# A change to a kernel

A Trainium2 kernel in Tile. Each change is traced through the code before it is run; then its result is given, and at the end why.

## The inputs

From the reference program:

~~~python
D_MODEL = 1024
BATCH = 1
SEQ = 1024
DEPTH = 1
CHUNK = 64
D_POOL = D_MODEL // 2
POOL_WINDOWS = (2, 4, 8, 16)
POOL_GROUPS = len(POOL_WINDOWS)
POOL_GC = D_POOL // POOL_GROUPS
D_MLSTM = D_MODEL // 2
N_HEADS = 4
HEAD_DIM = D_MLSTM // N_HEADS
CONV_K = 4
N_GROUPS = 4
EXPERTS_PER_GROUP = 8
N_EXPERTS = N_GROUPS * EXPERTS_PER_GROUP
TOP_K = 2
D_EXPERT = D_MODEL // 2
MOE_BLOCK = 128
EPS = 1e-6
SPLIT_SIZES = (D_POOL, D_MLSTM, D_MLSTM, D_MLSTM, D_MLSTM, N_HEADS, N_HEADS, D_MODEL, D_MODEL)
N_IN = sum(SPLIT_SIZES)
kernel_name = "hybrid_pool_mlstm_hmoe_block"
_drawn_inputs = setup_inputs
def setup_inputs(seed: int = 0) -> dict:
    key = jax.random.key(seed)
    ks = jax.random.split(key, 24)
    nrm = jax.random.normal
    f32 = jnp.float32
    x = nrm(ks[0], (BATCH, SEQ, D_MODEL), f32)
    g_mix = 1.0 + 0.1 * nrm(ks[1], (DEPTH, D_MODEL), f32)
    w_in = nrm(ks[2], (DEPTH, D_MODEL, N_IN), f32) * D_MODEL ** -0.5
    b_i = 0.1 * nrm(ks[3], (DEPTH, N_HEADS), f32)
    b_f = jnp.linspace(3.0, 6.0, N_HEADS, dtype=f32)[None] + 0.1 * nrm(ks[4], (DEPTH, N_HEADS), f32)
    b_if = jnp.concatenate([b_i, b_f], axis=-1)
    conv_q = nrm(ks[5], (DEPTH, CONV_K, D_MLSTM), f32) * CONV_K ** -0.5
    conv_k = nrm(ks[6], (DEPTH, CONV_K, D_MLSTM), f32) * CONV_K ** -0.5
    g_head = 1.0 + 0.1 * nrm(ks[7], (DEPTH, D_MLSTM), f32)
    w_pool = nrm(ks[8], (DEPTH, POOL_GROUPS, POOL_GC, POOL_GC), f32) * POOL_GC ** -0.5
    pool_scale = 1.0 + 0.1 * nrm(ks[9], (DEPTH, D_POOL), f32)
    w_br_a = nrm(ks[10], (DEPTH, D_POOL, D_MODEL), f32) * D_POOL ** -0.5
    w_br_b = nrm(ks[11], (DEPTH, D_MLSTM, D_MODEL), f32) * D_MLSTM ** -0.5
    w_out = nrm(ks[12], (DEPTH, D_MODEL, D_MODEL), f32) * D_MODEL ** -0.5
    g_ffn = 1.0 + 0.1 * nrm(ks[13], (DEPTH, D_MODEL), f32)
    w_rg = nrm(ks[14], (DEPTH, D_MODEL, N_GROUPS), f32) * D_MODEL ** -0.5
    b_rg = 0.01 * nrm(ks[15], (DEPTH, N_GROUPS), f32)
    w_re = nrm(ks[16], (DEPTH, D_MODEL, N_EXPERTS), f32) * D_MODEL ** -0.5
    b_re = 0.01 * nrm(ks[17], (DEPTH, N_EXPERTS), f32)
    w_e_gate = nrm(ks[18], (DEPTH, N_EXPERTS, D_MODEL, D_EXPERT), f32) * D_MODEL ** -0.5
    w_e_up = nrm(ks[19], (DEPTH, N_EXPERTS, D_MODEL, D_EXPERT), f32) * D_MODEL ** -0.5
    w_e_down = nrm(ks[20], (DEPTH, N_EXPERTS, D_EXPERT, D_MODEL), f32) * D_EXPERT ** -0.5
    g_final = 1.0 + 0.1 * nrm(ks[21], (D_MODEL,), f32)
    return {"x": x, "g_mix": g_mix, "w_in": w_in, "b_if": b_if, "conv_q": conv_q,
            "conv_k": conv_k, "g_head": g_head, "w_pool": w_pool, "pool_scale": pool_scale,
            "w_br_a": w_br_a, "w_br_b": w_br_b, "w_out": w_out, "g_ffn": g_ffn,
            "w_rg": w_rg, "b_rg": b_rg, "w_re": w_re, "b_re": b_re, "w_e_gate": w_e_gate,
            "w_e_up": w_e_up, "w_e_down": w_e_down, "g_final": g_final}
def setup_inputs(seed=0):
    import zlib
    import numpy as np
    out = dict(_drawn_inputs(seed))
    spreads = {}
    factors = {'b_rg': 42.114, 'b_re': 6.237}
    for name, (base, spread) in spreads.items():
        noise = np.random.default_rng([zlib.crc32(name.encode()), seed]).standard_normal(out[name].shape)
        drawn = base * np.exp(spread * noise) if base else spread * noise
        out[name] = __import__('jax').numpy.asarray(drawn.astype(out[name].dtype))
    for name, factor in factors.items():
        out[name] = (out[name] * factor).astype(out[name].dtype)
    return out
~~~

## The kernel

This version passes the check below. Parts that the changes do not touch are left out, as marked.

~~~python
from collections import deque
from contextlib import ExitStack
import concourse.bass as bass
import concourse.tile as tile
from concourse import mybir
from concourse.bass import ds
from concourse.masks import make_identity
from concourse._compat import with_exitstack
F32 = mybir.dt.float32
F32R = mybir.dt.float32r
BF = mybir.dt.bfloat16
I32 = mybir.dt.int32
U32 = mybir.dt.uint32
AF = mybir.ActivationFunctionType
OP = mybir.AluOpType
AX = mybir.AxisListType
P = 128
S = 1024
D = 1024
KT = D // P
TT = S // P
HS = 512
TH = HS // P
# ... lines 24 to 26 left out
NE = 32
NG = 4
EG = 8
FE = 512
EPS = 1e-6
BIG = 65536.0
# ... lines 33 to 35 left out
def kernel_body(
    ctx: ExitStack, tc: tile.TileContext,
    x, g_mix, w_in, b_if, conv_q, conv_k, g_head, w_pool, pool_scale, w_br_a, w_br_b, w_out,
    g_ffn, w_rg, b_rg, w_re, b_re, w_gate, w_up, w_down, g_final, out,
):
    nc = tc.nc
    PSUM = bass.MemoryType.PSUM
    xf = x.rearrange("b s d -> (b s) d")
    of = out.rearrange("b s d -> (b s) d")
    w_in = w_in[0]
    w_br_a, w_br_b, w_out = w_br_a[0], w_br_b[0], w_out[0]
    w_gate, w_up, w_down = w_gate[0], w_up[0], w_down[0]
# ... lines 48 to 54 stand in the diff
        return bass.AP(tensor=row.tensor, offset=row.offset, ap=[[0, P], [1, n]])
    identf = cp.tile([P, P], F32, name="identf")
    iotaf = cp.tile([P, P], BF, name="iotaf")
    pcol = cp.tile([P, 2], F32, name="pcol")
    nov_i = pcol[0:1, 1:2].bitcast(I32)
    pcol = pcol[:, 0:1]
    gates = cp.tile([P, TT, 2], F32, name="gates")
    eids = cp.tile([P, TT, 2], F32, name="eids")
# ... lines 63 to 68 stand in the diff
    wp = dn.enter_context(tc.tile_pool(name="wp", bufs=2))
    bxs = ctx.enter_context(ExitStack())
    rp = ctx.enter_context(tc.tile_pool(name="rp", bufs=2, side="right"))
    b8 = ctx.enter_context(tc.tile_pool(name="b8", bufs=4, side="right"))
    bx = bxs.enter_context(tc.tile_pool(name="bx", bufs=6))
    pt = bxs.enter_context(tc.tile_pool(name="pt", bufs=1))
    phs = ctx.enter_context(ExitStack())
    ph = phs.enter_context(tc.tile_pool(name="ph", bufs=1, side="right"))
    pp = dn.enter_context(tc.tile_pool(name="pp", bufs=1, space=PSUM))
    st = {"tk": 0, "every": 4}
# ... lines 79 to 84 left out
    def t2(shape, dt, name):
        return pt.tile(shape, dt, name=name, tag="t2", bufs=6)
# ... lines 87 to 94 left out
    xr = [blk([P, 2, D], F32, f"xr{t}") for t in range(2)]
    xr = [xr[t // 2][:, t % 2, :] for t in range(TH)]
    gmixb = cd.tile([P, D], F32, name="gmixb", tag="gb", bufs=2)
# ... lines 98 to 102 left out
    nc.sync.dma_start(gmixb, bcast(g_mix[0], D))
# ... lines 104 to 108 left out
    epsc = cd.tile([P, 2], F32, name="epsc")
    nc.gpsimd.memset(epsc, EPS)
    nc.scalar.activation(epsc[:, 1:2], epsc[:, 0:1], AF.Sqrt)
    make_identity(nc, identf)
    jp = t2([P, P], I32, "jp")
    nc.gpsimd.iota(jp, pattern=[[1, P]], base=0, channel_multiplier=-1)
    maskn = ph.tile([P, P], BF, name="maskn")
    ustrict = cd.tile([P, P], BF, name="ustrict")
    onesb = cd.tile([P, P], BF, name="onesb")
# ... lines 118 to 123 stand in the diff
    chn = cd.tile([P, 44], F32, name="chn")
    chv = ph.tile([44, P], F32, name="chv")
    bi = ph.tile([H, 2], F32, name="bi")
    wr = cd.tile([P, KT, NG + NE], F32, name="wr")
    brb = cd.tile([P, NG + NE], F32, name="brb")
    def consts():
        nc.gpsimd.tensor_scalar(maskn, jp, 0.0, NEG, op0=OP.is_lt, op1=OP.mult)
# ... lines 131 to 136 stand in the diff
    def late_consts():
        for n, sr in ((0, conv_q), (1, conv_k)):
            nc.sync.dma_start(chv[16 * n:16 * n + 16], sr[0].rearrange("j (c p) -> (j c) p", p=P))
        nc.sync.dma_start(chv[32:36], pool_scale[0].rearrange("(c p) -> c p", p=P))
        nc.sync.dma_start(chv[36:44], g_ffn[0].rearrange("(c p) -> c p", p=P))
        nc.sync.dma_start(gheadb, bcast(g_head[0], DP))
        tpc = mps([P, 44], "tpc")
        nc.tensor.transpose(tpc, chv, identf[0:44, 0:44])
        nc.vector.tensor_scalar(chn[:, 0:32], tpc[:, 0:32], 0.5, None, op0=OP.mult)
        nc.vector.tensor_copy(chn[:, 32:44], tpc[:, 32:44])
    for n in range(2):
# ... lines 148 to 153 stand in the diff
        nc.vector.tensor_scalar(gheadb, gheadb, 0.5, None, op0=OP.mult)
    rst = ph.tile([H, P], F32, name="rst")
    nc.vector.memset(rst, 1.0)
    zhist = ph.tile([P, 8, 3], F32, name="zhist")
    nc.gpsimd.memset(zhist, 0.0)
    uhist = ph.tile([P, 4, 16], F32, name="uhist")
    nc.gpsimd.memset(uhist, 0.0)
    ifz = ph.tile([P, TH, 2, 32], F32, name="ifz")
# ... lines 162 to 164 left out
    ohr = cd.tile([P, TT, 2, P], BF, name="ohr")
    enc = cd.tile([P, TT, 2, 3, NE], BF, name="enc")
    nc.gpsimd.memset(enc, 0.0)
    tp1 = cd.tile([P, TT], F32, name="tp1")
    for t in range(TT):
        nc.gpsimd.memset(tp1[:, t:t + 1], float((t + 1) * P))
    prevsum = cd.tile([P, NE], BF, name="prevsum")
    nc.gpsimd.memset(prevsum, 0.0)
    def m2(shape, name):
        return ph.tile(shape, F32, name=name, tag="m2", bufs=5)
    def rsqrt(out_ap, v, shape, pool_name, fast=False, explog=False):
        y = sm.tile(shape, F32, name=pool_name + "y", tag="ny" + str(shape[1]))
        a = sm.tile(shape, F32, name=pool_name + "a", tag="na" + str(shape[1]))
        ti = sm.tile(shape, I32, name=pool_name + "i", tag="ni" + str(shape[1]))
        if fast:
            nc.scalar.activation(y, v, AF.Sqrt)
            nc.vector.reciprocal(y, y)
        elif explog:
            nc.scalar.activation(y, v, AF.Ln)
            nc.scalar.activation(y, y, AF.Exp, scale=-0.5)
        else:
            nc.vector.tensor_single_scalar(ti, v.bitcast(I32), 1, op=OP.logical_shift_right)
            nc.vector.tensor_scalar(y.bitcast(I32), ti, -1, 0x5F3759DF, op0=OP.mult, op1=OP.add)
# ... lines 188 to 192 left out
    def split(hi, lo, src, eng=nc.vector):
        nc.scalar.activation(hi, src, AF.Copy)
        eng.tensor_tensor(lo, src, hi.bitcast(F32), op=OP.subtract)
    def wpiece(src, shape, name, raw=None, eng=nc.vector):
        if raw is None:
            raw = wp.tile([P] + shape, F32, name=name + "r", tag="raw", bufs=3)
            nc.sync.dma_start(raw, src)
        hi = wp.tile([P] + shape, F32R, name=name + "h", tag="whi", bufs=2)
        lo = wp.tile([P] + shape, F32R, name=name + "l", tag="wlo", bufs=2)
        split(hi, lo, raw, eng)
# ... lines 203 to 207 left out
    def mm3(o, ah, al, bh, bl, first, last):
        nc.tensor.matmul(o, ah, bh, start=first, stop=False)
        nc.tensor.matmul(o, ah, bl, start=False, stop=False)
        nc.tensor.matmul(o, al, bh, start=False, stop=last)
    pieces, ahead = deque(), []
    def prime():
        if pieces and not ahead:
            f, *args = pieces.popleft()
            ahead.append(f(*args))
    def take():
        prime()
        p = ahead.pop()
        prime()
        return p
    queue = deque()
# ... lines 223 to 237 left out
    man = ctx.enter_context(ExitStack())
    man.enter_context(tc.manual_schedule(engines={mybir.EngineType.PE}))
    def p0(hf, t):
        g = hf * TH + t
        if t == 0:
            if hf:
                st["gmix"] = cd.tile([P, D], F32, name="gmixb1", tag="gb", bufs=2)
                nc.sync.dma_start(st["gmix"], bcast(g_mix[0], D))
            else:
                st["gmix"] = gmixb
            st["hh", hf] = [blx([P, 4, HS], F32R, f"hTh{hf}{i}") for i in range(2)]
            st["hl", hf] = [blx([P, 4, HS], F32R, f"hTl{hf}{i}") for i in range(2)]
        if hf == 0:
            xt = xr[t]
        else:
            xt = wp.tile([P, D], F32, name=f"x{g}", tag="raw", bufs=3)
            nc.sync.dma_start(xt, xf[g * P:(g + 1) * P])
        xn = t4(t, [P, D], f"xn{hf}")
        ss = sm.tile([P, 1], F32, name=f"ss{g}", tag="ss")
        nc.scalar.activation(xn, xt, AF.Square, accum_out=ss)
        rs = sm.tile([P, 1], F32, name=f"rs{g}", tag="rs")
        if hf:
            nc.vector.tensor_scalar(ss, ss, 1.0 / D, EPS, op0=OP.mult, op1=OP.add)
            rsqrt(rs, ss, [P, 1], f"n{g}")
        else:
            r0_ = sm.tile([P, 1], F32, name=f"r0{g}", tag="ny1")
            a0 = sm.tile([P, 1], F32, name=f"a0{g}", tag="na1")
            eng = nc.vector
            nc.scalar.activation(r0_, ss, AF.Sqrt, scale=1.0 / D, bias=epsc[:, 0:1])
            eng.tensor_scalar(ss, ss, -0.5 / D, -0.5 * EPS, op0=OP.mult, op1=OP.add)
            nc.vector.reciprocal(r0_, r0_)
            eng.scalar_tensor_tensor(a0, r0_, r0_, ss, op0=OP.mult, op1=OP.mult)
            eng.scalar_tensor_tensor(rs, a0, 1.5, r0_, op0=OP.add, op1=OP.mult)
        if hf == 0 and t == 3:
            xm = blk([P, D], F32, f"xm{g}")
            nc.gpsimd.tensor_tensor(xm, xt, st["gmix"], op=OP.mult)
            nc.scalar.activation(xn, xm, AF.Copy, scale=rs)
        else:
            nc.vector.scalar_tensor_tensor(xn, xt, rs, st["gmix"], op0=OP.mult, op1=OP.mult)
        st["xn", t] = xn
    def p0t(hf, t):
        g = hf * TH + t
        xn = st["xn", t]
        for i in range(2):
            tp = mps([P, 4, P], f"htp{g}{i}")
            for k in range(4):
                kk = 4 * i + k
                nc.tensor.transpose(tp[:, k, :], xn[:, kk * P:(kk + 1) * P], identf)
            split(st["hh", hf][i][:, :, t * P:(t + 1) * P], st["hl", hf][i][:, :, t * P:(t + 1) * P], tp)
    def half_pieces(hf):
        def v_piece(ch, kh):
            return wpiece(v_src(ch, kh), [4, 256 + 8 * ch], f"wv{hf}{ch}{kh}")
        def o_piece(kk):
            return wpiece(w_in[kk * 256:(kk + 1) * 256, C_O:C_O + DP].rearrange("(k p) c -> p k c", p=P), [2, DP], f"wo{hf}{kk}")
        pieces.extend((v_piece, ch, kh) for ch in range(1 - hf, 2) for kh in range(2))
        pieces.extend((wcol, w_in, C_Q + n * P, KT, f"wq{hf}{n}") for n in range(2 * H))
        pieces.extend((o_piece, kk) for kk in range(4))
        pieces.extend((wcol, w_in, C_U + g * P, KT, f"wu{hf}{g}") for g in (3, 2, 1, 0))
# ... lines 296 to 300 left out
        pieces.extend((wo_piece, hf, ch, kk) for ch in range(2) for kk in range(4))
    def zT(hf, o, piece, mid=()):
        wh, wl = piece
        hh, hl = st["hh", hf], st["hl", hf]
# ... lines 305 to 319 left out
    def if_chain(hf):
# ... lines 321 to 323 left out
        nc.scalar.activation(e_s, e_s, AF.Exp, scale=-1.0)
        nc.scalar.activation(e_s, e_s, AF.Ln, bias=1.0)
# ... lines 326 to 328 left out
        for c in range(TH):
            cs = slice(c * P, (c + 1) * P)
# ... lines 331 to 334 left out
        rows = ph.tile([P, HS], F32, name=f"rows{hf}", tag="rows")
# ... lines 336 to 344 left out
        for c in range(TH):
            if c % 2 == 0:
                yield
            cs = slice(c * P, (c + 1) * P)
# ... lines 349 to 354 left out
    def u_cols(hf):
        rows = st["rows"]
# ... lines 357 to 375 left out
    def u_qk(hf, n, h, mid=()):
# ... lines 377 to 380 left out
        zt = t2([P, HS + 3], F32, f"zt{hf}{n}{h}")
# ... lines 382 to 395 left out
    def u_v(hf, ch, lead=False):
# ... lines 397 to 400 left out
        hh, hl = st.get(("hh", hf)), st.get(("hl", hf))
# ... lines 402 to 407 left out
        def part(kh, t, piece):
            wh, wl = piece
# ... lines 410 to 415 left out
        if lead:
            pcs = []
            for t in range(TH):
# ... lines 419 to 423 left out
                if t == 0:
                    hh, hl = st["hh", hf], st["hl", hf]
# ... lines 426 to 433 left out
        else:
            for kh in range(2):
                piece = take()
# ... lines 437 to 445 left out
    def u_o(hf):
        go = st["go"] = blk([P, TH, DP], F32, f"go{hf}")
        hh, hl = st["hh", hf], st["hl", hf]
        o = [acc([P, DP], f"o{hf}{t}") for t in range(TH)]
        for kk in range(4):
            wh, wl = take()
# ... lines 452 to 465 left out
        nc.sync.dma_start(wgt, bass.AP(tensor=r.tensor, offset=r.offset + c * P, ap=[[0, P], [HS, H], [1, P]]))
# ... lines 467 to 471 left out
    def ml_s(hf, c):
        g = hf * TH + c
        cs = slice(c * P, (c + 1) * P)
# ... lines 475 to 481 left out
    def ml_k(hf, c):
        g = hf * TH + c
        cs = slice(c * P, (c + 1) * P)
# ... lines 485 to 491 left out
    def ml_n(hf, c, h2):
        g = hf * TH + c
        cs = slice(c * P, (c + 1) * P)
# ... lines 495 to 537 left out
        sb = ph.tile([P, H, 6], F32, name=f"st{g}", tag="st", bufs=2)
# ... lines 539 to 551 left out
        nc.vector.tensor_scalar(vr, vr, EPS, None, op0=OP.add)
# ... lines 553 to 561 left out
    def ml_c(hf, c):
        g = hf * TH + c
        cs = slice(c * P, (c + 1) * P)
# ... lines 565 to 605 left out
    def branch(o, piece, j, sh, sl):
        wh, wl = piece
# ... lines 608 to 612 left out
    def u_ga(hf, c):
# ... lines 614 to 616 left out
        zp = take()
        zT(hf, o, zp, [(1, (u_po, hf, 1)), (6, (u_po, hf, 0))] if c == 0 else ())
        th = t2([P, HS], F32, f"tga{hf}{c}")
        nc.scalar.activation(th, o, AF.Tanh, scale=0.5)
        if c % 2 == 0:
            st["bp"] = take()
        yo = acc([P, HS], f"ya{hf}{c}")
        branch(yo, st["bp"], c % 2, st["plh"], st["pll"])
        nc.vector.scalar_tensor_tensor(st["ma", c // 4][:, c % 4, :], th, 1.0, yo, op0=OP.add, op1=OP.mult)
    def u_gb(hf, c):
# ... lines 627 to 630 left out
        zp = take()
        zT(hf, o, zp)
        th = t2([P, HS], F32, f"tgb{hf}{c}")
        nc.scalar.activation(th, o, AF.Tanh, scale=0.5)
# ... lines 635 to 638 left out
        yo = acc([P, HS], f"yb{hf}{c}")
        branch(yo, st["bp"], c % 2, st["hmh"], st["hml"])
        mt = t2([P, HS], F32, f"mt{hf}{c}")
        nc.vector.scalar_tensor_tensor(mt, th, 1.0, yo, op0=OP.add, op1=OP.mult)
# ... lines 643 to 663 left out
    def finish(hf, t, ch, o):
        g = hf * TH + t
        x1 = st["x1", hf][t]
# ... lines 667 to 669 left out
        nc.scalar.activation(sq, xs, AF.Square, accum_out=st["ssq"][:, t, ch:ch + 1])
        if ch == 1 and hf == 0:
            nc.sync.dma_start(x1d[g * P:(g + 1) * P], x1)
    def rt_tr(hf, t, k2):
# ... lines 674 to 681 left out
        tp = mps([P, 4, P], f"xtp{g}{k2}")
        for k in range(4):
            nc.tensor.transpose(tp[:, k, :], st["x1", hf][t][:, (4 * k2 + k) * P:(4 * k2 + k + 1) * P], identf)
# ... lines 685 to 693 left out
    def wo_piece(hf, ch, kk, n=0):
        return wpiece(wo_src(ch, kk), [2, 512], f"wo{hf}{ch}{kk}{n}")
    def wo_mm(hf, ch, kk, piece, t, first, last):
        if first:
            st["oo", t] = acc([P, 512], f"wo{hf}{ch}{t}")
        wh, wl = piece
# ... lines 700 to 716 left out
    def rt_rs(gr):
# ... lines 718 to 722 left out
        rs = sm.tile([P, n], F32, name=f"frs{hf}{t0}", tag=f"frs{hf * t0}", bufs=1)
# ... lines 724 to 726 left out
    def rt_rs1(t):
        ssq = st["ssq"]
        v, vh, y, a, ti = [st["f1"][:, m:m + 1] for m in range(1, 6)]
# ... lines 730 to 734 left out
        nc.vector.tensor_single_scalar(ti, v.bitcast(I32), 1, op=OP.logical_shift_right)
# ... lines 736 to 747 left out
    def rt_top(gr):
# ... lines 749 to 755 left out
            nc.vector.scalar_tensor_tensor(lg[:, t, 4:], lp[:, t, :], st["rs", t0 + t], brb, op0=OP.mult, op1=OP.add)
        yield
        g8 = half_tile(gr, [8], F32, "g8")
        gi = half_tile(gr, [8], U32, "gi")
# ... lines 760 to 841 left out
        nc.vector.scalar_tensor_tensor(xq, st["x1", hf][t], st["rs", t], st["gffn"], op0=OP.mult, op1=OP.mult)
# ... lines 843 to 867 left out
    ring = [(tag, pool) for tag, n, pool in RING for _ in range(n)]
    RA = len(ring)
    raws = {}
    EORD = [g * EG + i for i in range(EG) for g in range(NG)]
    order = []
# ... lines 873 to 877 left out
    where = {ec: n for n, ec in enumerate(order)}
    def rawslot(n, shape, name):
        tag, pool = ring[n % RA]
        pool = rp if pool == 0 else b8 if pool == 2 else r0 if tag == "r0" else r1
        return pool.tile(shape, F32, name=name, tag=tag, bufs=2 if pool is rp else dict((a, b) for a, b, _ in RING)[tag])
    def load(n, q=nc.sync):
        p_, c = order[n]
# ... lines 885 to 892 left out
        dst_ = raws[n] if c < 4 else raws[n].rearrange("p a b -> p (a b)").rearrange("p (a b) -> p a b", a=2)
        q.dma_start(dst_, srcap)
    def run(*calls):
        for c in calls:
            c[0](*c[1:])
    for hf in range(2):
# ... lines 899 to 913 left out
        else:
# ... lines 915 to 925 left out
            run(*vs)
            st["every"] = 8
        for n, m_ in enumerate(qk):
            run(m_)
# ... lines 930 to 948 left out
        bg((ml_c, hf, 2), (ml_h, hf, 3), (run,), (run,), (ml_c, hf, 3))
        run(*[(u_u, hf, g) for g in (3, 2, 1, 0)])
        for c in range(KT):
            u_ga(hf, c)
        for c in range(KT):
            u_gb(hf, c)
            if hf:
                if c == 0:
                    phs.close()
                    r0 = ctx.enter_context(tc.tile_pool(name="r0", bufs=1, side="right", reuse_waits="tile"))
                    load(0)
                    load(1)
                elif c <= 3:
                    load(c + 2)
                elif c == 5:
                    load(2)
        if hf:
            bxs.close()
            r1 = ctx.enter_context(tc.tile_pool(name="r1", bufs=1, side="right", reuse_waits="tile"))
        p4_start(hf)
        for ch in range(2):
            pcs = []
            for kk in range(4):
                pcs.append(take())
                for t in range(TH - hf * ch):
                    wo_mm(hf, ch, kk, pcs[kk], t, kk == 0, kk == 3)
                if hf == 0 and kk % 2 == 0:
                    p0(1, 2 * ch + kk // 2)
                    p0t(1, 2 * ch + kk // 2)
                if hf and 4 * ch + kk < 7:
                    load(6 + 4 * ch + kk, nc.scalar)
# ... lines 980 to 988 left out
    raws[RA - 1] = rawslot(RA - 1, [P, 4, FE], "x0")
    x0 = raws[RA - 1].rearrange("p a b -> p (a b)")[:, 0:D]
    nc.gpsimd.memset(x0, 0.0)
    st["f1"] = sm.tile([P, 6], F32, name="f1", tag="f1", bufs=1)
    st["ssq0"] = st["f1"][:, 0:1]
    nc.vector.tensor_scalar(st["ssq0"], st["ssq"][:, t, 0:1], D * EPS, None, op0=OP.add)
    vman = ExitStack()
    vman.enter_context(tc.manual_schedule(engines={mybir.EngineType.DVE, mybir.EngineType.SP}))
    run((rt_tr, 1, 0, 0), (rt_tr, 1, 0, 1), (rt_tr, 1, 1, 0), (rt_tr, 1, 1, 1), (rt_lg, ga_, 0))
    st["every"], st["tk"] = 1, 0
    bg((run, (rt_lg, ga_, 1), (rt_tr, 1, 2, 0)), (rt_tr, 1, 2, 1))
# ... lines 1000 to 1023 left out
    def decode(idp, n, src, dst, f):
        nc.vector.tensor_scalar(f, idp[:, 0, :], 0.0, BIG, op0=OP.is_equal, op1=OP.mult)
        nc.vector.scalar_tensor_tensor(src, idp[:, 0, :], -float(P), f, op0=OP.add, op1=OP.add)
        nc.vector.scalar_tensor_tensor(dst, idp[:, 1, :], float(S), src, op0=OP.mult, op1=OP.add)
# ... lines 1028 to 1034 left out
    for n in range(2 * TT):
        e_ = enc[:, n // 2, n % 2]
        nc.tensor.matmul(idp.rearrange("p a e -> p (a e)"), ohr[:, n // 2, n % 2, :], e_[:, 0:2, :].rearrange("p a e -> p (a e)"),
                         start=n == 0, stop=False)
        nc.tensor.matmul(idp[:, 0, :], ohr[:, n // 2, n % 2, :], e_[:, 2, :], start=False, stop=n == 2 * TT - 1)
    for i, src_ in enumerate([prevsum] + [st["rt", g][5][:, j, :] for g, m in ((0, 2), (2, 1), (3, 1)) for j in range(m)]):
        nc.tensor.matmul(cnp, onesb, src_, start=i == 0, stop=i == 4)
    decode(idp, NE, src, dst, sm.tile([P, NE], F32, name="idf", tag="idf", bufs=1))
    nbi = sm.tile([P, NE], I32, name="nbi", tag="nbi", bufs=1)
    nbf = nbi.bitcast(F32)
    cum = cp.tile([P, NE], F32, name="cum")
    nc.vector.tensor_scalar(nbi, cnp, float(P - 1), None, op0=OP.add)
    nc.vector.tensor_single_scalar(nbi, nbi, 7, op=OP.arith_shift_right)
    nc.vector.tensor_scalar(nbf, nbi, -1.0, 0.0, op0=OP.add, op1=OP.max)
    nc.vector.tensor_tensor_scan(cum, onesb[:, 0:NE], nbf, 0.0, op0=OP.mult, op1=OP.add)
    nc.vector.tensor_copy(nov_i, cum[0:1, NE - 1:NE])
    vman.close()
    dn.close()
# ... lines 1053 to 1058 stand in the diff
            return early[tag].pop(0)
        return mp.tile(shape, dt, name=name, tag=tag, bufs=bufs)
    ov = {}
    for tag, shape, dt, bufs in (("xy", [D], F32, 4), ("xl", [2, FE], F32, 1), ("xh", [KT, P], F32, 1), ("hp", [FE], F32, 1),
                                 ("hh", [4, P], F32, 1), ("hl", [4, P], F32, 1), ("whi", [2, FE], F32R, 3),
                                 ("wlo", [2, FE], F32R, 3)):
        ts = [mp.tile([P] + shape, dt, name=f"{tag}_{n}", tag=tag, bufs=bufs) for n in range(bufs)]
        if tag == "xy":
            xy = ts
        elif tag in ("wlo", "whi"):
# ... lines 1069 to 1073 left out
    def next_xy():
        nxy[0] += 1
        return xy[nxy[0] % 4]
    def gather(e):
        xgs[e] = next_xy() if e else x0
        nc.gpsimd.indirect_dma_start(out=xgs[e], out_offset=None, in_=xtd,
                                     in_offset=bass.IndirectOffsetOnAxis(ap=src[:, EORD[e]:EORD[e] + 1], axis=0),
                                     bounds_check=S - 1, oob_is_err=False)
    def xsplit(e, k2):
        xh, xl = st["x", e]
        ks = slice(4 * k2, 4 * k2 + 4)
        split(xh[:, ks, :], xl[:, ks, :], st["xtp", e][k2])
    def xtrans(e):
# ... lines 1087 to 1092 stand in the diff
        st["x", e] = (xh, xl)
        if e < 2:
            tp = [mq.tile([P, KT, P], F32, name=f"tp{e}{k2}", tag="yo" if k2 else "tr", bufs=1)[:, 0:4, :] for k2 in range(2)]
        else:
            t8 = mq.tile([P, KT, P], F32, name=f"tp{e}", tag="tr", bufs=1)
            tp = [t8[:, 0:4, :], t8[:, 4:8, :]]
        st["xtp", e] = tp
        for k in range(KT):
            nc.tensor.transpose(tp[k // 4][:, k % 4, :], xg[:, k * P:(k + 1) * P], identf)
            if e < 2 and k == 3:
# ... lines 1103 to 1108 stand in the diff
        if (ec, j) in pre:
            return pre.pop((ec, j))
        n = where[ec]
        if ld and j == 0 and n + RA < 6 * NE:
            load(n + RA)
        hi = mt([P, 2, FE], F32R, f"wh{n}{j}", "whi", 3)
        lo = mt([P, 2, FE], F32R, f"wl{n}{j}", "wlo", 3)
        split(hi, lo, raws[n][:, 2 * j:2 * j + 2, :])
        return hi, lo
    def mm6(os, ah, al, piece, first, last):
        wh, wl = piece
        for i in range(2):
            nc.tensor.matmul(os[i], ah[i], wh[:, i, :], start=first[i], stop=False)
            nc.tensor.matmul(os[i], al[i], wh[:, i, :], start=False, stop=False)
        for i in range(2):
            nc.tensor.matmul(os[i], ah[i], wl[:, i, :], start=False, stop=last[i])
    def gate_up(e, n, mid=None):
        xh, xl = st["x", e]
        o = mq.tile([P, FE], F32, name=f"gu{e}{n}", tag="gu", bufs=4)
# ... lines 1128 to 1185 stand in the diff
                                          in_=ys, in_offset=None, bounds_check=2 * S - 1, oob_is_err=False)
        for o_ in scat:
            tc.declare_no_dep(sc.ins, o_.ins, reason="rows of other slots")
        scat.append(sc)
        return sc
    spm = ctx.enter_context(ExitStack())
    spm.enter_context(tc.manual_schedule(engines={mybir.EngineType.SP, mybir.EngineType.Pool, mybir.EngineType.DVE,
                                                  mybir.EngineType.Activation}))
    gather(0)
    pre = {}
    nov = nc.values_load(nov_i[0:1, 0:1], min_val=0, max_val=16)
    for n in range(2):
        pre[((0, 0), n)] = piece((0, 0), n, False)
    spm.close()
    man.close()
    with tc.For_i(0, nov, 1) as it:
        z = ov["hl"].rearrange("p a b -> p (a b)")
        zi = z.bitcast(I32)
# ... lines 1204 to 1208 left out
        nc.vector.reduce_sum(ebs[:, 0:1], le, axis=AX.X)
        nc.vector.tensor_scalar(oe_i, ebs[0:1, 0:1], float(NE - 1), None, op0=OP.min)
        nc.vector.tensor_tensor(le, le, cum, op=OP.mult)
        nc.vector.reduce_max(ebs[:, 1:2], le, axis=AX.X)
        nc.vector.tensor_tensor(ebs[:, 1:2], itf, ebs[:, 1:2], op=OP.subtract)
        nc.vector.tensor_scalar(ebs[:, 1:2], ebs[:, 1:2], 1.0, float(P), op0=OP.add, op1=OP.mult)
        nc.vector.tensor_scalar(em, eids, ebs[:, 0:1], None, op0=OP.is_equal)
        nc.vector.tensor_scalar(rk, ranks, ebs[:, 1:2], None, op0=OP.subtract)
        oidp = mq.tile([P, KT, P], F32, name="oidp", tag="tr", bufs=1)[:, 0, 0:2].rearrange("p (a e) -> p a e", e=1)
        for n in range(2 * TT):
            oh = z[:, 128 + n % 2 * 64:192 + n % 2 * 64].bitcast(BF)
            nc.vector.tensor_scalar(oh, iotaf, rk[:, n // 2, n % 2:n % 2 + 1], None, op0=OP.is_equal)
# ... lines 1221 to 1223 left out
            nc.vector.tensor_scalar(en[:, 1:2], emn, float(n % 2), None, op0=OP.mult)
            nc.vector.tensor_scalar(en[:, 2:3], emn, float((n // 2 + 1) * P), None, op0=OP.mult)
            nc.tensor.matmul(oidp.rearrange("p a e -> p (a e)"), oh, en[:, 0:2], start=n == 0, stop=False)
            nc.tensor.matmul(oidp[:, 0, :], oh, en[:, 2:3], start=False, stop=n == 2 * TT - 1)
# ... lines 1228 to 1230 left out
        nc.gpsimd.indirect_dma_start(out=xg, out_offset=None, in_=xtd,
                                     in_offset=bass.IndirectOffsetOnAxis(ap=osrc[:, 0:1], axis=0),
                                     bounds_check=S - 1, oob_is_err=False)
        xT = ov["xh"]
        tp = mq.tile([P, KT, P], F32, name="otp", tag="tr", bufs=1)
        for k in range(KT):
            nc.tensor.transpose(tp[:, k, :], xg[:, k * P:(k + 1) * P], identf)
        nc.vector.tensor_copy(xT, tp)
        er = nc.sync.value_load(oe_i[0:1, 0:1], min_val=0, max_val=NE - 1)
        wts = [ov["xl"], xy[3].rearrange("p (k f) -> p k f", k=2)]
        ps = []
        nw = 0
        for n, w in ((0, w_gate), (1, w_up)):
            o = mq.tile([P, FE], F32, name=f"ogu{n}", tag="gu", bufs=4)
            for c in range(2):
                for half in range(2):
# ... lines 1247 to 1250 left out
                    for k in range(2):
                        kk = 4 * c + 2 * half + k
                        nc.tensor.matmul(o, xT[:, kk, :], wt[:, k, :], start=kk == 0, stop=kk == KT - 1)
            ps.append(o)
        hp = ov["hp"]
        nc.scalar.activation(hp, ps[0], AF.Silu)
        nc.vector.tensor_tensor(hp, hp, ps[1], op=OP.mult)
        tp = mq.tile([P, KT, P], F32, name="otp", tag="tr", bufs=1)[:, 0:4, :]
        for k in range(4):
            nc.tensor.transpose(tp[:, k, :], hp[:, k * P:(k + 1) * P], identf)
        hT = ov["hh"]
        nc.vector.tensor_copy(hT, tp)
        yo = mq.tile([P, 2, FE], F32, name="oy", tag="yo", bufs=1)
        yo = [yo[:, n, :] for n in range(2)]
        for c in range(2):
            for k in range(2):
# ... lines 1267 to 1270 left out
                for n in range(2):
                    nc.tensor.matmul(yo[n], hT[:, 2 * c + k, :], wt[:, n, :], start=c == 0 and k == 0,
                                     stop=c == 1 and k == 1)
        ys = xy[0]
        for n in range(2):
            nc.vector.tensor_copy(ys[:, n * 512:(n + 1) * 512], yo[n])
        nc.gpsimd.indirect_dma_start(out=yd, out_offset=bass.IndirectOffsetOnAxis(ap=odst[:, 0:1], axis=0),
                                     in_=ys, in_offset=None, bounds_check=2 * S - 1, oob_is_err=False)
    man = ctx.enter_context(ExitStack())
    man.enter_context(tc.manual_schedule(engines={mybir.EngineType.PE}))
    fman = ExitStack()
    fman.enter_context(tc.manual_schedule(engines={mybir.EngineType.DVE, mybir.EngineType.Activation}))
    nc.gpsimd.memset(xy[1], 0.0)
    gather(1)
    for n in (2, 3, 0):
        nc.gpsimd.memset(xy[n], 0.0)
    load(RA)
    xtrans(0)
    fman.close()
    load(RA - 1)
    def y_lo(t):
        lo_reads.append(nc.sync.dma_start(zs[t], yd[2 * t * P:(2 * t + 2) * P].rearrange("(a p) d -> p a d", p=P)))
    def z_lo(g):
# ... lines 1294 to 1310 stand in the diff
                y_lo(t)
            x1s = [rawslot(6 * NE + 4 + t, [P, 2, D], f"x1r{t}") for t in range(2)] + st["x1p", 1]
            for t in range(2):
                y_lo(t)
                nc.sync.dma_start(x1s[t], x1d[2 * t * P:(2 * t + 2) * P].rearrange("(a p) d -> p a d", p=P))
# ... lines 1316 to 1397 stand in the diff
def kernel(**inputs):
    import numpy as _np
    import concourse.bacc as _bacc
    import concourse.tile as _tile
    from concourse import mybir as _mybir
    from concourse.bass_utils import run_bass_kernel_spmd as _run
    nc = _bacc.Bacc("TRN2", target_bir_lowering=False, num_devices=1)
    arrays, args = {}, []
    for name in _INS:
        a = _np.asarray(inputs[name])
        if name == 'w_in':
            a = _np.concatenate([a[..., :2048], a[..., 2560:2568], a[..., 2048:2560], a[..., 2568:]], axis=-1)
# ... lines 1410 to 1415 left out
        args.append(nc.dram_tensor(f"in_{name}_dram", a.shape, _mybir.dt.from_np(a.dtype), kind="ExternalInput").ap())
    for i, (shape, dtype) in enumerate(_OUTS):
        dt = _mybir.dt.from_np(_np.dtype(dtype))
        args.append(nc.dram_tensor(f"out_{i}_dram", shape, dt, kind="ExternalOutput").ap())
# ... lines 1420 to 1423 left out
~~~

## The check

Each version is built for the chip and then run in the instruction-level simulator with its race detector on. The run must end, and the outputs must be finite and agree with the reference within bounds. A version can fail by a data race, a semaphore race, a deadlock, NaN or inf, wrong values, a read of memory that it has not written, or a refusal by the build. The simulator fills memory that was never written with NaN and refuses most reads of bytes that still belong to an earlier tile. Tile gives a tile its slot at its first write; tiles of one tag take their slots in the order in which the code first writes them, while other ready work may be reordered; a deadlock over slots is found when the kernel is built.

## Change 1, to the kernel above

~~~diff
--- before.py
+++ after.py
@@ -48,7 +48,8 @@
     cp = ctx.enter_context(tc.tile_pool(name="cp", bufs=1))
     dram = ctx.enter_context(tc.tile_pool(name="dram", bufs=1, space=bass.MemoryType.DRAM))
     xtd = dram.tile([S, D], F32, name="xtd")
-    x1d = dram.tile([HS, D], F32, name="x1d")
+    x1d = dram.tile([S, D], F32, name="x1d")
+    gd = dram.tile([S, 2], F32, name="gd")
     yd = dram.tile([2 * S, D], F32, name="yd")
     rd = [dram.tile([H, HS], F32, name=f"rd{hf}") for hf in range(2)]
     def bcast(row, n):
@@ -63,6 +64,8 @@
     ranks = cp.tile([P, TT, 2], F32, name="ranks")
     src = cp.tile([P, NE], I32, name="src")
     dst = cp.tile([P, NE], I32, name="dst")
+    tokf = cp.tile([P, TT], F32, name="tokf")
+    oix = cp.tile([P, TT], I32, name="oix")
     dn = ctx.enter_context(ExitStack())
     cd = dn.enter_context(tc.tile_pool(name="cd", bufs=1))
     sm = dn.enter_context(tc.tile_pool(name="sm", bufs=2))
@@ -118,6 +121,8 @@
     nc.gpsimd.memset(onesb, 1.0)
     iota_i = t2([P, P], I32, "iota_i")
     nc.gpsimd.iota(iota_i, pattern=[[1, P]], base=0, channel_multiplier=0)
+    tok_i = cd.tile([P, TT], I32, name="tok_i")
+    nc.gpsimd.iota(tok_i, pattern=[[P, TT]], base=0, channel_multiplier=1)
     pcol_i = cd.tile([P, 1], I32, name="pcol_i")
     nc.gpsimd.iota(pcol_i, pattern=[[0, 1]], base=0, channel_multiplier=1)
     gheadb = ph.tile([P, DP], F32, name="gheadb")
@@ -131,6 +136,7 @@
         nc.gpsimd.tensor_scalar(ustrict, jp, 0.0, None, op0=OP.is_gt)
         nc.gpsimd.tensor_copy(iotaf, iota_i)
         nc.gpsimd.tensor_copy(pcol, pcol_i)
+        nc.gpsimd.tensor_copy(tokf, tok_i)
         for g in range(4):
             for j in range(2 ** (g + 1)):
                 nc.gpsimd.memset(rcnt[:, g, j:j + 1] if j + 1 < 2 ** (g + 1) else rcnt[:, g, j:], 1.0 / (j + 1))
@@ -148,6 +154,10 @@
         nc.sync.dma_start(bi[:, n:n + 1], b_if[0, n * H:(n + 1) * H].rearrange("(h o) -> h o", o=1))
     rcnt = ph.tile([P, 4, 16], F32, name="rcnt")
     def late_consts2():
+        zt = t2([P, HS], F32, "zeros")
+        nc.gpsimd.memset(zt, 0.0)
+        nc.sync.dma_start(yd[S:2 * S].rearrange("(p t) (a d) -> p (t a) d", p=P, d=HS),
+                          zt[:, None, :].to_broadcast([P, 2 * TT, HS]))
         wpl_r = t2([P, 4, P], F32, "wplr")
         nc.sync.dma_start(wpl_r, w_pool[0].rearrange("g c d -> c g d"))
         split(wpl_h, wpl_l, wpl_r)
@@ -1053,6 +1063,7 @@
     mo = ctx.enter_context(ExitStack())
     mp = mo.enter_context(tc.tile_pool(name="mp", bufs=1, reuse_waits="tile"))
     mq = mo.enter_context(tc.tile_pool(name="mq", bufs=1, space=PSUM, reuse_waits="tile"))
+    LAST = 2
     early = {}
     def mt(shape, dt, name, tag, bufs):
         if early.get(tag):
@@ -1087,6 +1098,8 @@
         xg = xgs[e]
         if e == 1:
             xh, xl = st["x", 0]
+        elif e == NE - 1:
+            xh, xl = mt([P, KT, P], F32, f"xh{e}", "xh", 1), None
         else:
             xh = mt([P, KT, P], F32R, f"xh{e}", "xh", 1)
             xl = mt([P, KT, P], F32R, f"xl{e}", "xl", 1)
@@ -1103,6 +1116,8 @@
                 xsplit(e, 0)
         if e == 0:
             xsplit(e, 1)
+        elif e == NE - 1:
+            nc.scalar.activation(xh, t8, AF.Copy)
         elif e > 1:
             split(xh, xl, t8)
     def piece(ec, j, ld=True):
@@ -1128,58 +1143,63 @@
         for c in range(2):
             for j in range(2):
                 kk = 4 * c + 2 * j
+                if e == NE - 1:
+                    for i in range(2):
+                        nc.tensor.matmul(o, xh[:, kk + i, :], raws[where[e, 2 * n + c]][:, 2 * j + i, :],
+                                         start=kk + i == 0, stop=kk + i == KT - 1)
+                    continue
                 mm6([o, o], [xh[:, kk + i, :] for i in range(2)], [xl[:, kk + i, :] for i in range(2)],
                     piece((e, 2 * n + c), j), (kk == 0, False), (False, kk == KT - 2))
             if mid and c == 0:
                 mid[0](*mid[1:])
         return o
     def glu(e, og, ou):
-        hp = mt([P, FE], F32, f"hp{e}", "hp", 1)
+        hp = st["hp", e] = mt([P, FE], F32, f"hp{e}", "hp", 1)
         nc.scalar.activation(hp, og, AF.Silu)
+        if ou is not None:
+            glu2(e, ou)
+    def glu2(e, ou):
+        hp = st["hp", e]
         nc.vector.tensor_tensor(hp, hp, ou, op=OP.mult)
-        st["hp", e] = hp
     def htrans(e):
         hp = st["hp", e]
         tp = mq.tile([P, KT, P], F32, name=f"th{e}", tag="tr", bufs=1)[:, 0:4, :]
         for k in range(4):
             nc.tensor.transpose(tp[:, k, :], hp[:, k * P:(k + 1) * P], identf)
-        if e == NE - 1:
-            hh, hl = [mt([P, KT, P], F32R, f"h{n}{e}", "x" + n, 1)[:, 0:4, :] for n in "hl"]
+        if e >= NE - LAST:
+            hh, hl = mt([P, 4, P], F32, f"hh{e}", "hh" if e == NE - LAST else "hl", 1), None
+            st["hcopy", e] = (nc.scalar.activation, hh, tp, AF.Copy)
+            if e < NE - 1:
+                run(st["hcopy", e])
         else:
             hh = mt([P, 4, P], F32R, f"hh{e}", "hh", 1)
             hl = mt([P, 4, P], F32R, f"hl{e}", "hl", 1)
-        split(hh, hl, tp)
+            split(hh, hl, tp)
         st["h", e] = (hh, hl)
     scat = []
-    def down(e):
+    def down(e, mid=None):
         hh, hl = st["h", e]
         if e == NE - 1:
             yo = [mq.tile([P, FE], F32, name=f"y{e}{n}", tag="gu", bufs=4) for n in range(2)]
+            order_ = [(kk, n) for kk in range(3) for n in range(2)] + [(3, 0), (3, 1)]
         else:
             yo2 = mq.tile([P, 2, FE], F32, name=f"y{e}", tag="yo", bufs=1)
             yo = [yo2[:, n, :] for n in range(2)]
+            order_ = [(kk, n) for kk in range(4) for n in range(2)]
+        if e >= NE - LAST:
+            for kk, n in order_:
+                if mid and (kk, n) == (2, 0):
+                    mid()
+                nc.tensor.matmul(yo[n], hh[:, kk, :], raws[where[e, 4 + kk // 2]][:, 2 * (kk % 2) + n, :],
+                                 start=kk == 0, stop=kk == 3)
+            return yo if e == NE - 1 else yo2
         for c in range(2):
-            if e == NE - 2 and c == 1:
-                htrans(NE - 1)
             for k in range(2):
                 kk = 2 * c + k
-                if e == NE - 1 and kk == 3:
-                    z_lo(low.pop(0))
-                    wh, wl = piece((e, 4 + c), k)
-                    for n in range(2):
-                        nc.tensor.matmul(yo[n], hh[:, kk, :], wh[:, n, :], start=False, stop=False)
-                        nc.tensor.matmul(yo[n], hl[:, kk, :], wh[:, n, :], start=False, stop=False)
-                        nc.tensor.matmul(yo[n], hh[:, kk, :], wl[:, n, :], start=False, stop=True)
-                    continue
                 mm6(yo, [hh[:, kk, :]] * 2, [hl[:, kk, :]] * 2,
                     piece((e, 4 + c), k), (kk == 0, kk == 0), (kk == 3, kk == 3))
         ys = next_xy()
-        if e == NE - 1:
-            nc.scalar.activation(ys[:, 0:FE], yo[0], AF.Copy)
-            nc.vector.tensor_copy(ys[:, FE:FE + 256], yo[1][:, 0:256])
-            nc.scalar.activation(ys[:, FE + 256:], yo[1][:, 256:], AF.Copy)
-        else:
-            nc.scalar.activation(ys, yo2.rearrange("p n f -> p (n f)"), AF.Copy)
+        nc.scalar.activation(ys, yo2.rearrange("p n f -> p (n f)"), AF.Copy)
         return ys
     def scatter(e, ys):
         sc = nc.gpsimd.indirect_dma_start(out=yd, out_offset=bass.IndirectOffsetOnAxis(ap=dst[:, EORD[e]:EORD[e] + 1], axis=0),
@@ -1294,17 +1314,98 @@
         t, a = g // 2, g % 2
         nc.vector.scalar_tensor_tensor(zs[t][:, a, :], zs[t][:, a, :], gates[:, g, 0:1], x1s[t][:, a, :],
                                        op0=OP.mult, op1=OP.add)
-    lo_reads, low = [], [4, 5, 6, 7]
-    for e in range(NE + 1):
-        if e < NE:
-            og = gate_up(e, 0, (htrans, e - 1) if e else None)
-            glu(e, og, gate_up(e, 1, None if e else (xtrans, 1)))
-            if e + 2 < NE:
-                gather(e + 2)
-            if e == 0:
-                xsplit(1, 1)
-            elif e + 1 < NE:
-                xtrans(e + 1)
+    sm = ctx.enter_context(tc.tile_pool(name="smf", bufs=1))
+    fin = sm.tile([P, 4 * (TT + LAST) + 3], F32, name="fin")
+    NF = TT + LAST
+    ss, rs, na, vh = [fin[:, i * NF:(i + 1) * NF] for i in range(4)]
+    epsf, warm, s2 = [fin[:, 4 * NF + i:4 * NF + i + 1] for i in range(3)]
+    gsl = [tokf[:, 2 * i:2 * i + 2] for i in range(LAST)]
+    oc = na[:, 0:TT].rearrange("p (t a) -> p t a", a=1)
+    def own_rows():
+        for t in range(TH):
+            nc.sync.dma_start(x1d[(TH + t) * P:(TH + t + 1) * P], st["x1", 1][t])
+        nc.sync.dma_start(gd.rearrange("(t p) a -> p t a", p=P), gates)
+        nc.vector.tensor_scalar(oc, eids[:, :, 1:2], float(EORD[NE - 1]), None, op0=OP.is_equal)
+        for i in range(1, LAST):
+            nc.vector.scalar_tensor_tensor(oc, eids[:, :, 1:2], float(EORD[NE - 1 - i]), oc, op0=OP.is_equal, op1=OP.add)
+        nc.vector.scalar_tensor_tensor(oc, ranks[:, :, 1:2], float(P), oc, op0=OP.is_lt, op1=OP.mult)
+        nc.vector.scalar_tensor_tensor(oix, oc[:, :, 0], BIG, tokf, op0=OP.mult, op1=OP.add)
+    def pick(i, dst_, table):
+        p_ = NE - LAST + i
+        nc.gpsimd.indirect_dma_start(out=dst_, out_offset=None, in_=table,
+                                          in_offset=bass.IndirectOffsetOnAxis(ap=src[:, EORD[p_]:EORD[p_] + 1], axis=0),
+                                          bounds_check=S - 1, oob_is_err=False)
+    def y_hi(g):
+        nc.sync.dma_start(x1s[g // 2][:, g % 2, :], yd[S + g * P:S + (g + 1) * P])
+    def zy(g):
+        return zs[g // 2][:, g % 2, :], x1s[g // 2][:, g % 2, :]
+    def fin_m(g):
+        z, y = zy(g)
+        nc.vector.scalar_tensor_tensor(z, y, gates[:, g, 1:2], z, op0=OP.mult, op1=OP.add)
+    def fin_q(g):
+        nc.scalar.activation(spare[:, g % 2, :], zy(g)[0], AF.Square, accum_out=ss[:, g:g + 1])
+    def fin_s(gs):
+        nc.scalar.activation(rs[:, gs], ss[:, gs], AF.Sqrt, scale=1.0 / D, bias=epsf)
+        nc.scalar.activation(vh[:, gs], ss[:, gs], AF.Copy, scale=-0.5 / D, bias=-0.5 * EPS)
+    def fin_r(gs):
+        r, n, v = rs[:, gs], na[:, gs], vh[:, gs]
+        nc.vector.reciprocal(r, r)
+        nc.vector.tensor_tensor(n, r, r, op=OP.mult)
+        nc.vector.tensor_tensor(n, n, v, op=OP.mult)
+        nc.vector.scalar_tensor_tensor(r, n, 1.5, r, op0=OP.add, op1=OP.mult)
+    outs = []
+    def put(rows, ix):
+        d = nc.gpsimd.indirect_dma_start(out=of, out_offset=bass.IndirectOffsetOnAxis(ap=ix, axis=0),
+                                         in_=rows, in_offset=None, bounds_check=S - 1, oob_is_err=False)
+        for o_ in outs:
+            tc.declare_no_dep(d.ins, o_.ins, reason="rows of other tokens")
+        outs.append(d)
+    def fin_o(g):
+        z, y = zy(g)
+        nc.vector.scalar_tensor_tensor(y, z, rs[:, g:g + 1], gfb, op0=OP.mult, op1=OP.mult)
+        put(y, oix[:, g:g + 1])
+    def sl_b(i):
+        nc.vector.scalar_tensor_tensor(sa[i], sb_[i], gsl[i][:, 0:1], sa[i], op0=OP.mult, op1=OP.add)
+    def halves(i):
+        return [(st["yl", i][n], slice(n * FE, (n + 1) * FE)) for n in range(2)] if i else \
+            [(st["yl", i].rearrange("p n f -> p (n f)"), slice(0, D))]
+    def sl_z(i):
+        for y, cs in halves(i):
+            nc.vector.scalar_tensor_tensor(sa[i][:, cs], y, gsl[i][:, 1:2], sa[i][:, cs], op0=OP.mult, op1=OP.add)
+    def sl_q(i):
+        for n, (y, cs) in enumerate(halves(i)):
+            nc.scalar.activation(sb_[i][:, cs], sa[i][:, cs], AF.Square, accum_out=s2 if n else ss[:, TT + i:TT + i + 1])
+    def sl_o(i):
+        g = TT + i
+        nc.vector.scalar_tensor_tensor(sb_[i], sa[i], rs[:, g:g + 1], gfb, op0=OP.mult, op1=OP.mult)
+        e_ = EORD[NE - LAST + i]
+        put(sb_[i], src[:, e_:e_ + 1])
+    def sl_a(i):
+        nc.vector.tensor_tensor(ss[:, TT + i:TT + i + 1], ss[:, TT + i:TT + i + 1], s2, op=OP.add)
+    def pair(t):
+        return slice(2 * t, 2 * t + 2)
+    def one(i):
+        return slice(TT + i, TT + i + 1)
+    steps = dict(l=(z_lo, int), m=(fin_m, int), q=(fin_q, int), o=(fin_o, int),
+                 s=(fin_s, lambda c: pair(int(c))), r=(fin_r, lambda c: pair(int(c))),
+                 S=(fin_s, lambda c: one(int(c))), R=(fin_r, lambda c: one(int(c))),
+                 B=(sl_b, int), Z=(sl_z, int), Q=(sl_q, int), O=(sl_o, int), A=(sl_a, int))
+    def seq(text):
+        for w_ in text.split():
+            f, cv_ = steps[w_[0]]
+            f(cv_(w_[1]))
+    lo_reads = []
+    for e in range(NE - 1):
+        og = gate_up(e, 0, (htrans, e - 1) if e else None)
+        glu(e, og, gate_up(e, 1, None if e else (xtrans, 1)))
+        if e + 2 < NE:
+            gather(e + 2)
+        if e == 0:
+            xsplit(1, 1)
+        else:
+            xtrans(e + 1)
+        if e == 1:
+            own_rows()
         if e == NE - NG + 1:
             zs = [rawslot(6 * NE + t, [P, 2, D], f"z{t}") for t in range(TH)]
             for t in (2, 3):
@@ -1316,82 +1417,47 @@
             spare = rawslot(6 * NE + 6, [P, 2, D], "spare")
             gfb = rawslot(6 * NE + 7, [P, D], "gfb")
             nc.sync.dma_start(gfb, bcast(g_final, D))
-            yhi = [rawslot(6 * NE + 8 + t, [P, 2, D], f"yh{t}") for t in range(TH)]
+        if e == NE - LAST:
+            nc.gpsimd.memset(epsf, EPS)
+            sa, sb_ = [next_xy(), None], [mt([P, D], F32, "sb0", "xl", 1), next_xy()]
+            for i in range(LAST):
+                pick(i, gsl[i], gd)
+            pick(0, sa[0], x1d)
+            pick(1, sb_[1], yd)
+            pick(0, sb_[0], yd)
         if e:
             ys = down(e - 1)
             sc = scatter(e - 1, ys)
             for r_ in lo_reads:
                 tc.declare_no_dep(sc.ins, r_.ins, reason="the last expert of a group is no token's lower one")
-    man.close()
-    sm = ctx.enter_context(tc.tile_pool(name="smf", bufs=1))
-    fin = sm.tile([P, 4 * TT + 4], F32, name="fin")
-    s2 = fin[:, 4 * TT + 2:]
-    ss, rs, na, vh = [fin[:, i * TT:(i + 1) * TT] for i in range(4)]
-    epsf, warm = fin[:, 4 * TT:4 * TT + 1], fin[:, 4 * TT + 1:4 * TT + 2]
-    nc.gpsimd.memset(epsf, EPS)
-    nc.scalar.activation(warm, epsf, AF.Square)
-    nc.scalar.activation(warm, warm, AF.Sqrt)
-    def y_hi(g):
-        nc.sync.dma_start(yhi[g // 2][:, g % 2, :], yd[S + g * P:S + (g + 1) * P])
-    def zy(g):
-        return zs[g // 2][:, g % 2, :], yhi[g // 2][:, g % 2, :]
-    def fin_m(g):
-        z, y = zy(g)
-        nc.vector.scalar_tensor_tensor(z, y, gates[:, g, 1:2], z, op0=OP.mult, op1=OP.add)
-    def fin_q(g):
-        for i, (z, cs) in enumerate(zp.get(g, [(zy(g)[0], slice(0, D))])):
-            nc.scalar.activation(spare[:, g % 2, cs], z, AF.Square, accum_out=ss[:, g:g + 1] if i == 0 else s2[:, g - 6:g - 5])
-    zp, zbs = {}, {}
-    def fin_a(t):
-        nc.vector.tensor_tensor(ss[:, 6:8], ss[:, 6:8], s2, op=OP.add)
-    def fin_s(t):
-        gs = slice(2 * t, 2 * t + 2)
-        nc.scalar.activation(rs[:, gs], ss[:, gs], AF.Sqrt, scale=1.0 / D, bias=epsf)
-        nc.scalar.activation(vh[:, gs], ss[:, gs], AF.Copy, scale=-0.5 / D, bias=-0.5 * EPS)
-    def fin_r(t):
-        gs = slice(2 * t, 2 * t + 2)
-        r, n, v = rs[:, gs], na[:, gs], vh[:, gs]
-        nc.vector.reciprocal(r, r)
-        nc.vector.tensor_tensor(n, r, r, op=OP.mult)
-        nc.vector.tensor_tensor(n, n, v, op=OP.mult)
-        nc.vector.scalar_tensor_tensor(r, n, 1.5, r, op0=OP.add, op1=OP.mult)
-    def fin_o(g):
-        z, y = zy(g)
-        for zz, cs in zp.get(g, [(z, slice(0, D))]):
-            nc.vector.scalar_tensor_tensor(y[:, cs], zz, rs[:, g:g + 1], gfb[:, cs], op0=OP.mult, op1=OP.mult)
-    def fin_d(t, a):
-        g = 2 * t + a
-        nc.sync.dma_start(of[g * P:(g + 1) * P], yhi[t][:, a, :])
+        if e == NE - LAST:
+            sa[1] = mt([P, D], F32, "sa1", "whi", 3)
+            pick(1, sa[1], x1d)
+            seq('l4 l5 l6 l7')
+    e = NE - 1
     fs = ctx.enter_context(ExitStack())
     fs.enter_context(tc.manual_schedule(engines={mybir.EngineType.DVE, mybir.EngineType.Activation, mybir.EngineType.Pool}))
-    for g in range(TT):
+    for g in (4, 5, 6, 7, 0, 1, 2, 3):
+        if g == 0:
+            seq('l0 l1 l2 l3')
         y_hi(g)
-    onpe = (4, 5, 6, 7)
-    dg = mt([P, 4, P], F32, "dg", "hp", 1)
-    for i, g in enumerate(onpe):
-        nc.scalar.activation(dg[:, i, :], identf, AF.Copy, scale=gates[:, g, 1:2])
-    for g in low + [0, 1, 2, 3]:
-        z_lo(g)
-    for g in onpe:
-        if g < 6:
-            z = mq.tile([P, 2, FE], F32, name=f"zp{g}", tag="tr" if g == 4 else "yo", bufs=1)
-            zb = [z[:, n, :] for n in range(2)]
-            zp[g] = [(z.rearrange("p n f -> p (n f)"), slice(0, D))]
-        else:
-            zb = [mq.tile([P, FE], F32, name=f"zp{g}{n}", tag="gu", bufs=4) for n in range(2)]
-            zp[g] = [(zb[n], slice(n * FE, (n + 1) * FE)) for n in range(2)]
-        zbs[g] = zb
-        for n in range(2):
-            nc.tensor.matmul(zb[n], identf, zy(g)[0][:, n * FE:(n + 1) * FE], start=True, stop=False)
-    for i, g in enumerate(onpe):
-        for n in range(2):
-            nc.tensor.matmul(zbs[g][n], dg[:, i, :], zy(g)[1][:, n * FE:(n + 1) * FE], start=False, stop=True)
-    steps = dict(m=fin_m, a=fin_a, q=fin_q, s=fin_s, r=fin_r, o=fin_o)
-    for w_ in 'm0 q0 m1 q1 s0 m2 q2 m3 q3 s1 r0 o0 o1 r1 q4 q5 s2 o2 o3 q6 q7 a3 s3 r2 o4 o5 r3 o6 o7'.split():
-        steps[w_[0]](int(w_[1]))
-    for t in range(TH):
-        for a in range(2):
-            fin_d(t, a)
+    og = gate_up(e, 0, (htrans, e - 1))
+    glu(e, og, None)
+    nc.scalar.activation(warm, epsf, AF.Sqrt)
+    ou = gate_up(e, 1)
+    seq('B0 B1 m4 q4 m5 q5 s2 m6 q6 m7 q7')
+    glu2(e, ou)
+    def mid():
+        htrans(e)
+        seq('r2 m0 q0 o4')
+        run(st["hcopy", e])
+        seq('s3 o5 m1 q1')
+    st["yl", 0] = down(e - 1, mid)
+    seq('Z0 Q0 s0 r3 o6 o7 S0 m2 q2 R0 O0 r0')
+    st["yl", 1] = down(e)
+    seq('o0 m3 q3 s1 o1 Z1 Q1 A1 S1 r1 o2 R1 O1 o3')
+    fs.close()
+    man.close()
 _INS = ['x', 'g_mix', 'w_in', 'b_if', 'conv_q', 'conv_k', 'g_head', 'w_pool', 'pool_scale', 'w_br_a', 'w_br_b',
         'w_out', 'g_ffn', 'w_rg', 'b_rg', 'w_re', 'b_re', 'w_e_gate', 'w_e_up', 'w_e_down', 'g_final']
 _OUTS = [((1, 1024, 1024), 'float32')]
~~~

### Trace

1. Hunks in order.
   - `x1d` grows to [S, D] and `gd` [S, 2] is new in DRAM. `tokf` and `oix` are added to `cp`, `tok_i` to `cd`, with an iota and a copy.
   - `late_consts2` zeroes `yd[S:2*S]` from a `t2` tile.
   - `LAST = 2`. Expert 31 gets plain F32 `xh` and no `xl`; its gate/up matmuls read `raws` directly.
   - `glu` is split. `htrans` and `down` take F32 paths for experts 30 and 31.
   - The tail drops `yhi`. Tokens of the last two experts are finished in slot order through `sa`, `sb_`, `gsl` and `pick`. Output goes by indirect `put`.

2. Index columns. `pattern=[[P, TT]]` with `channel_multiplier=1` gives t*128 + p: partition 5, t=0 gives 5, and t=7 gives 901. `gd` is written as "(t p) a -> p t a", so row 901 holds the gates of token 901. `oc` is 1 where the upper expert is EORD[31] or EORD[30]; it is then multiplied by `ranks < 128`. Those tokens get tok + 65536 in `oix`, beyond `bounds_check=S - 1`, so `fin_o` skips them. Tokens of rank 128 or more were handled in the overflow loop and keep their own index. The two sets of output rows are therefore disjoint, which supports `declare_no_dep` in `put`.

3. Are the rows that `y_hi` reads written? Upper rows for experts 30 and 31 are no longer scattered, because the last `scatter` is for 29. The zeroing pattern has p=128, t=8, a=2, d=512; the t step 1024 and a step 512 merge to 16 steps of 512. All of `yd[S:2*S]` is written, so this closes on the zero DMA.

4. Does `y_hi` overwrite a live `x1s`? `l4`..`l7` run at e=30, and `l0 l1 l2 l3` are issued before `y_hi(0)`. `own_rows` reads `st["x1", 1]` at e=1. Tile tracks these write-after-read pairs, so the order holds.

5. Rotation of `xy`. Each trip takes two: `gather(e + 2)`, then `ys`. With gather(31) in slot A at e=29 and ys(28) in A+1, e=30 gives `sa[0]` = A+2, `sb_[1]` = A+3 and ys(29) = A. `xtrans(31)` is written before that last use. A+2 held x of expert 30, already transposed; A+3 held ys(27). These are the persistent tiles `ts`, zeroed by `memset(xy[...])`, so partial gathers leave finite bytes of the same tile.

6. PSUM. `gu` has 4 buffers: og and ou of 31 plus the two `yo` of 31. `yl[0]` stays in `yo`, which nothing takes afterwards. `htrans(31)` takes `tr` after expert 30's transpose was copied. Transposes and matmuls write F32, and stationary and moving operands are both F32. No bank is short.

7. Could the in-order tail deadlock? The ACT order is hcopy30, Silu, Sqrt, q4 to q7, then within `mid` q0, then hcopy31. q4 needs m4, which needs `y_hi(4)`, which needs scatter 29, already issued. `glu2` follows m7 on DVE; PE's `htrans(31)` waits for it, and kk=0 and 1 of `down(30)` need only `hh30`. `hcopy` 31 is needed only by `down(31)`. No cycle appears in the printed lines. The `RING` table and `order` are left out, so the slot behind `spare` cannot be counted exactly.

8. Sum of squares. Q0 writes `ss[:, 8]` from a whole row. Q1 writes `ss[:, 9]` and `s2`, and A1 adds them before S1. B reads `sb_` before Q overwrites it. The algebra x1 + g0*y_lo + g1*y_hi matches `z_lo` plus `fin_m`.

9. Now `sb_[0] = mt([P, D], F32, "sb0", "xl", 1)` and `sa[1] = mt([P, D], F32, "sa1", "whi", 3)`. Unlike the `xy` tiles these are fresh tiles in reused slots: `sb0` succeeds expert 30's `xl`, and `sa1` succeeds an old `wh` weight piece. Their first writer is `pick`, an indirect gather with `bounds_check=S - 1, oob_is_err=False`. Which rows does it write?

10. `decode` gives the index of an empty slot: idp is 0, f = 65536, src = 0 - 128 + 65536 = 65408. That exceeds 1023, so the row is skipped. There are 2048 assignments over 32 experts, about 64 per expert, so roughly half of the 128 rows of EORD[30] and EORD[31] are empty.

11. Who writes those rows under the names `sb0` and `sa1`? The only memset in the block is `nc.gpsimd.memset(epsf, EPS)`. `sl_b` is `scalar_tensor_tensor(sa[i], sb_[i], gsl[i][:, 0:1], sa[i], ...)` over all 128 partitions. It reads the empty rows of `sb0` for i=0 and of `sa1` for i=1. Those bytes were last written by `xl30` and by an old weight piece.

12. Would the numbers suffer? The stale bytes are finite, and each row stays on its partition. `put(sb_[i], src[:, ...])` skips the same empty rows, so the output would be right. The fault is one of access, not value: the check refuses a read of bytes that still belong to an earlier tile. The one escape is that an indirect DMA counts as writing its whole destination; the Trainium skill does not say how skipped rows count.

13. `gsl` lies in `tokf`, whose bytes were all written by the copy, and `own_rows` has read them by e=1. The same question closes there, since it is one tile throughout.

14. Weighing. Indices, zero fill, engine order and PSUM hold on the printed lines. The open fault is the read in `B0` of the never-filled rows of `sb0`, followed by `B1` on `sa1`; it occurs on every schedule as long as any slot is empty. No earlier race or build refusal was found. The forecast is a refused read of another tile's data, with a pass remaining possible if skipped rows count as written.

Verdict before the run: it reads memory that it has not written, or goes out of bounds (chance of passing: 42 in 100).

### Result

The version passed the check. It also gave the right result on a Trainium2 chip.

## Why change 1 passed

A near version failed with a data race:

~~~text
RaceCondition: Single-core race (core 0)
READ(yd_63) without proper synchronization with prior op WRITE(yd_63) that updates DMASW7_49 to 128, but this READ only waited on DMASW7_49 >= 112. Both are SDMA packets (numbered per (queue, engine) ring, over the whole run, in the order their producers registered them): prior is packet #61 on SWDGE queue 0 (qPoolDynamic) engine 6; current is packet #65 on SWDGE queue 0 (qPoolDynamic) engine 0: different SDMA engines of one queue, and nothing but a waited semaphore orders packets across engines. Remedy: wait the earlier DMA's semaphore before issuing the later one, or keep every packet of one [cut]
[cut]
~~~

From that version to this one:

~~~diff
--- before.py
+++ after.py
@@ -1333,10 +1333,7 @@
     def pick(i, dst_, table):
         p_ = NE - LAST + i
-        gi = nc.gpsimd.indirect_dma_start(out=dst_, out_offset=None, in_=table,
+        nc.gpsimd.indirect_dma_start(out=dst_, out_offset=None, in_=table,
                                           in_offset=bass.IndirectOffsetOnAxis(ap=src[:, EORD[p_]:EORD[p_] + 1], axis=0),
                                           bounds_check=S - 1, oob_is_err=False)
-        if table is yd:
-            for o_ in scat[-3:]:
-                tc.declare_no_dep(gi.ins, o_.ins, reason="the last expert of a group is no token's lower one")
     def y_hi(g):
         nc.sync.dma_start(x1s[g // 2][:, g % 2, :], yd[S + g * P:S + (g + 1) * P])
@@ -1423,8 +1420,9 @@
         if e == NE - LAST:
             nc.gpsimd.memset(epsf, EPS)
-            sa, sb_ = [next_xy(), None], [mt([P, D], F32, "sb0", "xl", 1), None]
+            sa, sb_ = [next_xy(), None], [mt([P, D], F32, "sb0", "xl", 1), next_xy()]
             for i in range(LAST):
                 pick(i, gsl[i], gd)
             pick(0, sa[0], x1d)
+            pick(1, sb_[1], yd)
             pick(0, sb_[0], yd)
         if e:
@@ -1434,7 +1432,5 @@
                 tc.declare_no_dep(sc.ins, r_.ins, reason="the last expert of a group is no token's lower one")
         if e == NE - LAST:
-            sb_[1] = next_xy()
             sa[1] = mt([P, D], F32, "sa1", "whi", 3)
-            pick(1, sb_[1], yd)
             pick(1, sa[1], x1d)
             seq('l4 l5 l6 l7')
~~~

The easiest break is `pick(1, sb_[1], yd)` and `pick(0, sb_[0], yd)`: Pool gathers of lower-expert rows that earlier Pool scatters wrote. The DMA page decides the case: DMAs of one queue are unordered, and only the full completion count shows that data landed.

The passing `pick` declares no exemption, so Tile makes both gathers wait for every earlier scatter, positions 0 to 28. Both stand before `scatter(29)`, which keeps its own dependency on them because they are not in `lo_reads`.

The near version cut that wait with `for o_ in scat[-3:]:`. `EORD` puts four groups at each step, so only positions 28 to 31 are last experts. At `pick(0, sb_[0], yd)` the three scatters were 26, 27 and 28; at the later `pick(1, sb_[1], yd)` they were 27, 28 and 29. Positions 26 and 27 are the next-to-last experts of the groups of 30 and 31, so, if a token's two experts share a group as the reason string implies, they can hold exactly the rows wanted.

The message fits: a `yd_63` READ on the Pool queue waited for 112 where the WRITE brings 128, one increment of 16 short. The pair is not named; likely a `yd` pick against an exempted scatter. The kept exemption covers `lo_reads` against scatters 28 and 29 only, where its reason is true.

The trace in hindsight. Steps 11 and 14 went wrong. Step 11 asked "Who writes those rows under the names `sb0` and `sa1`?" and took skipped gather rows as unwritten. Step 12 admitted that this rested on how an indirect DMA counts, yet step 14 called the read present "on every schedule". The run raised no refusal; likely the gather counts as a write of its whole destination. Step 12 already held the sound part: the leftover bytes are finite, stay on their own partitions, and `put` skips the same rows through the same `src` column. That supports right output, though not the checker's rule.

No step visited the order of the `yd` picks after the scatters. Step 3 asked only about `y_hi`, and step 5 only about slots. The printed `pick` has no `declare_no_dep`, and both picks stand above `ys = down(e - 1)`; reading those lines beside `EORD` would have closed the place. The slot count of step 5 and the coverage of step 3 recount correctly.

To carry over. When gathers from a DRAM table follow scatters into it on one DMA queue, check that each gather keeps its dependency on every scatter that can hold its rows, and work out by index which scatters any `declare_no_dep` names.
